# Expert-routing hand-over: filler matmuls on the tensor engine, split first gathers, and a reordered token-residual computation

A Trainium2 kernel in raw Bass, reviewed for correctness before it was run.

## The reference

~~~python
import math
import jax, jax.numpy as jnp
from jax import lax
import numpy as np
D_MODEL = 1024
BATCH = 1
SEQ = 256
DEPTH = 1
MLA_HEADS = 8
MLA_Q_RANK = 384
MLA_KV_RANK = 256
MLA_NOPE = 64
MLA_ROPE = 32
MLA_V = 64
MLA_SCALE = 1.0 / math.sqrt(MLA_NOPE + MLA_ROPE)
ROPE_THETA = 10000.0
FOX_HEADS = 8
FOX_DIM = 64
FOX_SCALE = 1.0 / math.sqrt(FOX_DIM)
D_FF = 2816
CONV_WIDTH = 3
BLOCK_Q = 128
EPS = 1e-6
N_ADA = 6
IN_SPLITS = (
    MLA_Q_RANK,
    MLA_KV_RANK,
    MLA_ROPE,
    FOX_HEADS * FOX_DIM,
    FOX_HEADS * FOX_DIM,
    FOX_HEADS * FOX_DIM,
    FOX_HEADS,
    D_MODEL,
    D_MODEL,
)
D_IN = sum(IN_SPLITS)
IN_OFFSETS = tuple(int(v) for v in np.cumsum(IN_SPLITS)[:-1])
def rmsnorm(x, g):
    xf = x.astype(jnp.float32)
    y = xf * lax.rsqrt(jnp.mean(xf * xf, axis=-1, keepdims=True) + EPS)
    return (y * g.astype(jnp.float32)).astype(x.dtype)
def rope(x, positions):
    r = x.shape[-1]
    inv_freq = ROPE_THETA ** (-jnp.arange(0, r, 2, dtype=jnp.float32) / r)
    ang = positions.astype(jnp.float32)[..., None] * inv_freq
    cos = jnp.cos(ang)[:, :, None, :]
    sin = jnp.sin(ang)[:, :, None, :]
    xf = x.astype(jnp.float32)
    x1, x2 = xf[..., : r // 2], xf[..., r // 2:]
    out = jnp.concatenate([x1 * cos - x2 * sin, x2 * cos + x1 * sin], axis=-1)
    return out.astype(x.dtype)
def causal_block_attention(q, k, v, scale, log_cum=None):
    b, s, h, dk = q.shape
    nb = s // BLOCK_Q
    idx = jnp.arange(nb)
    qb = q.reshape(b, nb, BLOCK_Q, h, dk).transpose(1, 0, 2, 3, 4)
    key_pos = jnp.arange(s)
    if log_cum is not None:
        f_keys = log_cum.transpose(0, 2, 1)
        fb = log_cum.reshape(b, nb, BLOCK_Q, h).transpose(1, 0, 2, 3)
        xs = (idx, qb, fb)
    else:
        xs = (idx, qb)
    def one_block(args):
        i, qi = args[0], args[1]
        logits = jnp.einsum('bqhd,bkhd->bhqk', qi, k,
                            preferred_element_type=jnp.float32) * scale
        if log_cum is not None:
            fi = args[2].transpose(0, 2, 1)
            logits = logits + (fi[..., :, None] - f_keys[:, :, None, :])
        q_pos = i * BLOCK_Q + jnp.arange(BLOCK_Q)
        mask = key_pos[None, :] <= q_pos[:, None]
        logits = jnp.where(mask[None, None], logits, -jnp.inf)
        p = jax.nn.softmax(logits, axis=-1)
        return jnp.einsum('bhqk,bkhd->bqhd', p.astype(v.dtype), v)
    out = lax.map(one_block, xs)
    return out.transpose(1, 0, 2, 3, 4).reshape(b, s, h, v.shape[-1])
def hybrid_mixer(h, positions, w_in, q_norm_g, w_uq, kv_norm_g, w_ukv, b_forget,
                 w_o_mla, w_o_fox, w_out):
    b, s, _ = h.shape
    proj = h @ w_in
    cq, ckv, k_rope, fq, fk, fv, f_logit, g_mla, g_fox = jnp.split(proj, IN_OFFSETS, axis=-1)
    q = (rmsnorm(cq, q_norm_g) @ w_uq).reshape(b, s, MLA_HEADS, MLA_NOPE + MLA_ROPE)
    q_nope, q_rope = q[..., :MLA_NOPE], q[..., MLA_NOPE:]
    kv = (rmsnorm(ckv, kv_norm_g) @ w_ukv).reshape(b, s, MLA_HEADS, MLA_NOPE + MLA_V)
    k_nope, v_mla = kv[..., :MLA_NOPE], kv[..., MLA_NOPE:]
    q_rope = rope(q_rope, positions)
    k_rope = rope(k_rope[:, :, None, :], positions)
    q_mla = jnp.concatenate([q_nope, q_rope], axis=-1)
    k_mla = jnp.concatenate(
        [k_nope, jnp.broadcast_to(k_rope, (b, s, MLA_HEADS, MLA_ROPE))], axis=-1)
    o_mla = causal_block_attention(q_mla, k_mla, v_mla, MLA_SCALE).reshape(b, s, MLA_HEADS * MLA_V)
    log_f = jax.nn.log_sigmoid(f_logit.astype(jnp.float32) + b_forget.astype(jnp.float32))
    f_cum = jnp.cumsum(log_f, axis=1)
    o_fox = causal_block_attention(
        fq.reshape(b, s, FOX_HEADS, FOX_DIM), fk.reshape(b, s, FOX_HEADS, FOX_DIM),
        fv.reshape(b, s, FOX_HEADS, FOX_DIM), FOX_SCALE, f_cum).reshape(b, s, FOX_HEADS * FOX_DIM)
    y = jax.nn.sigmoid(g_mla) * (o_mla @ w_o_mla) + jax.nn.sigmoid(g_fox) * (o_fox @ w_o_fox)
    return y @ w_out
def conv_ffn(h, w_up, conv_w, conv_b, w_down):
    s = h.shape[1]
    u = h @ w_up
    up = jnp.pad(u, ((0, 0), (CONV_WIDTH - 1, 0), (0, 0)))
    u = conv_b + sum(conv_w[j] * up[:, j:j + s] for j in range(CONV_WIDTH))
    gate, val = u[..., :D_FF], u[..., D_FF:]
    return (jax.nn.silu(gate) * val) @ w_down
def modulate(hn, shift, scale):
    return hn * (1.0 + scale[:, None, :]) + shift[:, None, :]
def first_inputs(seed: int = 0) -> dict:
    key = jax.random.key(seed)
    ks = jax.random.split(key, 24)
    nrm = lambda k, shape, fan: jax.random.normal(k, shape, jnp.float32) * (fan ** -0.5)
    L = DEPTH
    x = jax.random.normal(ks[0], (BATCH, SEQ, D_MODEL), jnp.float32)
    c = jax.random.normal(ks[1], (BATCH, D_MODEL), jnp.float32)
    offsets = jax.random.randint(ks[2], (BATCH, 1), 0, 4096, dtype=jnp.int32)
    positions = offsets + jnp.arange(SEQ, dtype=jnp.int32)[None, :]
    return {
        "x": x,
        "c": c,
        "positions": positions,
        "w_ada": 0.5 * nrm(ks[3], (L, D_MODEL, N_ADA * D_MODEL), D_MODEL),
        "b_ada": 0.01 * jax.random.normal(ks[4], (L, N_ADA * D_MODEL), jnp.float32),
        "norm_mix_g": 1.0 + 0.1 * jax.random.normal(ks[5], (L, D_MODEL), jnp.float32),
        "w_in": nrm(ks[6], (L, D_MODEL, D_IN), D_MODEL),
        "q_norm_g": 1.0 + 0.1 * jax.random.normal(ks[7], (L, MLA_Q_RANK), jnp.float32),
        "w_uq": nrm(ks[8], (L, MLA_Q_RANK, MLA_HEADS * (MLA_NOPE + MLA_ROPE)), MLA_Q_RANK),
        "kv_norm_g": 1.0 + 0.1 * jax.random.normal(ks[9], (L, MLA_KV_RANK), jnp.float32),
        "w_ukv": nrm(ks[10], (L, MLA_KV_RANK, MLA_HEADS * (MLA_NOPE + MLA_V)), MLA_KV_RANK),
        "b_forget": jax.random.uniform(ks[11], (L, FOX_HEADS), jnp.float32, 1.0, 6.0),
        "w_o_mla": nrm(ks[12], (L, MLA_HEADS * MLA_V, D_MODEL), MLA_HEADS * MLA_V),
        "w_o_fox": nrm(ks[13], (L, FOX_HEADS * FOX_DIM, D_MODEL), FOX_HEADS * FOX_DIM),
        "w_out": nrm(ks[14], (L, D_MODEL, D_MODEL), D_MODEL),
        "norm_ffn_g": 1.0 + 0.1 * jax.random.normal(ks[15], (L, D_MODEL), jnp.float32),
        "w_up": nrm(ks[16], (L, D_MODEL, 2 * D_FF), D_MODEL),
        "conv_w": nrm(ks[17], (L, CONV_WIDTH, 2 * D_FF), CONV_WIDTH),
        "conv_b": 0.01 * jax.random.normal(ks[18], (L, 2 * D_FF), jnp.float32),
        "w_down": nrm(ks[19], (L, D_FF, D_MODEL), D_FF),
        "norm_final_g": 1.0 + 0.1 * jax.random.normal(ks[20], (D_MODEL,), jnp.float32),
    }
def first_block(x, c, positions, w_ada, b_ada, norm_mix_g, w_in, q_norm_g, w_uq, kv_norm_g,
              w_ukv, b_forget, w_o_mla, w_o_fox, w_out, norm_ffn_g, w_up, conv_w, conv_b,
              w_down, norm_final_g):
    c_act = jax.nn.silu(c)
    for l in range(DEPTH):
        ada = c_act @ w_ada[l] + b_ada[l]
        sh_m, sc_m, g_m, sh_f, sc_f, g_f = jnp.split(ada, N_ADA, axis=-1)
        h = modulate(rmsnorm(x, norm_mix_g[l]), sh_m, sc_m)
        mix = hybrid_mixer(h, positions, w_in[l], q_norm_g[l], w_uq[l], kv_norm_g[l], w_ukv[l],
                           b_forget[l], w_o_mla[l], w_o_fox[l], w_out[l])
        x = x + g_m[:, None, :] * mix
        h = modulate(rmsnorm(x, norm_ffn_g[l]), sh_f, sc_f)
        x = x + g_f[:, None, :] * conv_ffn(h, w_up[l], conv_w[l], conv_b[l], w_down[l])
    return rmsnorm(x, norm_final_g)
D_MIX = D_MODEL
D_CONV = D_MIX // 2
D_ATTN = D_MIX - D_CONV
CONV_GROUPS = 8
HEAD_DIM = 64
V_DIM = 2 * HEAD_DIM
N_HEADS = D_ATTN // V_DIM
Q_WIDTH = N_HEADS * 2 * HEAD_DIM
D_IN_2 = 3 * D_CONV + 2 * Q_WIDTH + N_HEADS * V_DIM
Q_BLOCK = 128
N_EXPERT_GROUPS = 4
EXPERTS_PER_GROUP = 8
TOP_K = 2
D_EXPERT = D_MODEL // 2
def rms_norm(x, g):
    xf = x.astype(jnp.float32)
    y = xf * lax.rsqrt(jnp.mean(xf * xf, axis=-1, keepdims=True) + EPS)
    return (y * g.astype(jnp.float32)).astype(x.dtype)
def lambda_init(layer_idx):
    return 0.8 - 0.6 * math.exp(-0.3 * layer_idx)
def causal_depthwise_conv(u, w):
    K = w.shape[0]
    S = u.shape[1]
    up = jnp.pad(u, ((0, 0), (K - 1, 0), (0, 0)))
    y = up[:, 0:S, :] * w[0]
    for k in range(1, K):
        y = y + up[:, k:k + S, :] * w[k]
    return y
def short_conv_group(xc, b_gate, c_gate, conv_w, conv_out_g):
    y = b_gate * causal_depthwise_conv(c_gate * xc, conv_w)
    Bsz, S, _ = y.shape
    yg = y.reshape(Bsz, S, CONV_GROUPS, D_CONV // CONV_GROUPS)
    yg = rms_norm(yg, jnp.ones((D_CONV // CONV_GROUPS,), y.dtype))
    return yg.reshape(Bsz, S, D_CONV) * conv_out_g.astype(y.dtype)
def diff_attention_group(q, k, v, q_norm_g, k_norm_g, lq1, lk1, lq2, lk2, subln_g, lam_init):
    Bsz, S, _ = q.shape
    q = rms_norm(q.reshape(Bsz, S, N_HEADS, 2, HEAD_DIM), q_norm_g) * (HEAD_DIM ** -0.5)
    k = rms_norm(k.reshape(Bsz, S, N_HEADS, 2, HEAD_DIM), k_norm_g)
    v = v.reshape(Bsz, S, N_HEADS, V_DIM)
    qT = q.transpose(0, 2, 3, 1, 4)
    kT = k.transpose(0, 2, 3, 1, 4)
    vT = v.transpose(0, 2, 1, 3)
    lam = (jnp.exp(jnp.sum(lq1.astype(jnp.float32) * lk1.astype(jnp.float32)))
           - jnp.exp(jnp.sum(lq2.astype(jnp.float32) * lk2.astype(jnp.float32)))
           + lam_init)
    key_pos = jnp.arange(S)
    n_blocks = S // Q_BLOCK
    def one_block(i):
        start = i * Q_BLOCK
        qb = lax.dynamic_slice_in_dim(qT, start, Q_BLOCK, axis=3)
        s = jnp.einsum('bhcqd,bhckd->bhcqk', qb, kT).astype(jnp.float32)
        q_pos = start + jnp.arange(Q_BLOCK)
        mask = key_pos[None, :] <= q_pos[:, None]
        s = jnp.where(mask, s, -jnp.inf)
        p = jax.nn.softmax(s, axis=-1)
        a = (p[:, :, 0] - lam * p[:, :, 1]).astype(vT.dtype)
        return jnp.einsum('bhqk,bhkv->bqhv', a, vT)
    out = lax.map(one_block, jnp.arange(n_blocks))
    out = out.transpose(1, 0, 2, 3, 4).reshape(Bsz, S, N_HEADS, V_DIM)
    out = rms_norm(out, subln_g) * (1.0 - lam_init)
    return out.reshape(Bsz, S, D_ATTN)
def hierarchical_moe(h, w_router_group, w_router_expert, w_gate, w_up, w_down):
    T = h.shape[0]
    G, E = N_EXPERT_GROUPS, EXPERTS_PER_GROUP
    p_group = jax.nn.softmax(jnp.einsum('td,dg->tg', h, w_router_group).astype(jnp.float32), axis=-1)
    g_idx = jnp.argmax(p_group, axis=-1)
    g_gate = jnp.max(p_group, axis=-1)
    logits_e = jnp.einsum('td,de->te', h, w_router_expert).astype(jnp.float32).reshape(T, G, E)
    logits_sel = jnp.take_along_axis(logits_e, g_idx[:, None, None], axis=1)[:, 0]
    top_vals, top_idx = lax.top_k(logits_sel, TOP_K)
    top_w = jax.nn.softmax(top_vals, axis=-1)
    exp_w = jnp.sum(jax.nn.one_hot(top_idx, E, dtype=jnp.float32) * top_w[..., None], axis=1)
    comb = (jax.nn.one_hot(g_idx, G, dtype=jnp.float32)[:, :, None]
            * exp_w[:, None, :] * g_gate[:, None, None]).astype(h.dtype)
    y = jnp.zeros_like(h)
    for g in range(G):
        hg = jnp.einsum('td,edf->tef', h, w_gate[g])
        hu = jnp.einsum('td,edf->tef', h, w_up[g])
        act = jax.nn.silu(hg) * hu * comb[:, g, :, None]
        y = y + jnp.einsum('tef,efd->td', act, w_down[g])
    return y
def second_inputs(seed: int = 0) -> dict:
    key = jax.random.key(seed)
    ks = jax.random.split(key, 20)
    f32 = jnp.float32
    G, E, F = N_EXPERT_GROUPS, EXPERTS_PER_GROUP, D_EXPERT
    def nrm(k, shape, scale):
        return jax.random.normal(k, shape, f32) * scale
    return {
        "x": nrm(ks[0], (BATCH, SEQ, D_MODEL), 1.0),
        "attn_norm_g": 1.0 + nrm(ks[1], (DEPTH, D_MODEL), 0.02),
        "w_in": nrm(ks[2], (DEPTH, D_MODEL, D_IN_2), D_MODEL ** -0.5),
        "conv_w": nrm(ks[3], (DEPTH, CONV_WIDTH, D_CONV), CONV_WIDTH ** -0.5),
        "conv_out_g": 1.0 + nrm(ks[4], (DEPTH, D_CONV), 0.02),
        "q_norm_g": 1.0 + nrm(ks[5], (DEPTH, HEAD_DIM), 0.02),
        "k_norm_g": 1.0 + nrm(ks[6], (DEPTH, HEAD_DIM), 0.02),
        "lambda_q1": nrm(ks[7], (DEPTH, HEAD_DIM), 0.1),
        "lambda_k1": nrm(ks[8], (DEPTH, HEAD_DIM), 0.1),
        "lambda_q2": nrm(ks[9], (DEPTH, HEAD_DIM), 0.1),
        "lambda_k2": nrm(ks[10], (DEPTH, HEAD_DIM), 0.1),
        "attn_subln_g": 1.0 + nrm(ks[11], (DEPTH, V_DIM), 0.02),
        "w_out": nrm(ks[12], (DEPTH, D_MIX, D_MODEL), D_MIX ** -0.5),
        "ffn_norm_g": 1.0 + nrm(ks[13], (DEPTH, D_MODEL), 0.02),
        "w_router_group": nrm(ks[14], (DEPTH, D_MODEL, G), D_MODEL ** -0.5),
        "w_router_expert": nrm(ks[15], (DEPTH, D_MODEL, G * E), D_MODEL ** -0.5),
        "w_exp_gate": nrm(ks[16], (DEPTH, G, E, D_MODEL, F), D_MODEL ** -0.5),
        "w_exp_up": nrm(ks[17], (DEPTH, G, E, D_MODEL, F), D_MODEL ** -0.5),
        "w_exp_down": nrm(ks[18], (DEPTH, G, E, F, D_MODEL), F ** -0.5),
    }
def second_block(x, attn_norm_g, w_in, conv_w, conv_out_g, q_norm_g, k_norm_g,
              lambda_q1, lambda_k1, lambda_q2, lambda_k2, attn_subln_g, w_out,
              ffn_norm_g, w_router_group, w_router_expert, w_exp_gate, w_exp_up, w_exp_down):
    Bsz, S, D = x.shape
    split_points = [D_CONV, 2 * D_CONV, 3 * D_CONV,
                    3 * D_CONV + Q_WIDTH, 3 * D_CONV + 2 * Q_WIDTH]
    h = x
    for l in range(DEPTH):
        lam_init = lambda_init(l)
        hn = rms_norm(h, attn_norm_g[l])
        proj = jnp.einsum('bsd,de->bse', hn, w_in[l])
        xc, b_gate, c_gate, q, k, v = jnp.split(proj, split_points, axis=-1)
        y_conv = short_conv_group(xc, b_gate, c_gate, conv_w[l], conv_out_g[l])
        y_attn = diff_attention_group(q, k, v, q_norm_g[l], k_norm_g[l],
                                      lambda_q1[l], lambda_k1[l], lambda_q2[l], lambda_k2[l],
                                      attn_subln_g[l], lam_init)
        mix = jnp.concatenate([y_conv, y_attn], axis=-1)
        h = h + jnp.einsum('bse,ed->bsd', mix, w_out[l])
        hn2 = rms_norm(h, ffn_norm_g[l]).reshape(Bsz * S, D)
        y_ffn = hierarchical_moe(hn2, w_router_group[l], w_router_expert[l],
                                 w_exp_gate[l], w_exp_up[l], w_exp_down[l])
        h = h + y_ffn.reshape(Bsz, S, D)
    return h
def setup_inputs(seed=0):
    out = dict(first_inputs(seed))
    for name, value in second_inputs(seed + 1).items():
        if name != "x":
            out[name + "_2"] = value
    return out
def reference(
    x, c, positions, w_ada, b_ada, norm_mix_g, w_in, q_norm_g, w_uq, kv_norm_g, w_ukv, b_forget,
    w_o_mla, w_o_fox, w_out, norm_ffn_g, w_up, conv_w, conv_b, w_down, norm_final_g,
    attn_norm_g_2, w_in_2, conv_w_2, conv_out_g_2, q_norm_g_2, k_norm_g_2, lambda_q1_2,
    lambda_k1_2, lambda_q2_2, lambda_k2_2, attn_subln_g_2, w_out_2, ffn_norm_g_2,
    w_router_group_2, w_router_expert_2, w_exp_gate_2, w_exp_up_2, w_exp_down_2,
):
    x = first_block(
        x, c, positions, w_ada, b_ada, norm_mix_g, w_in, q_norm_g, w_uq, kv_norm_g, w_ukv,
        b_forget, w_o_mla, w_o_fox, w_out, norm_ffn_g, w_up, conv_w, conv_b, w_down,
        norm_final_g,
    )
    return second_block(
        x, attn_norm_g_2, w_in_2, conv_w_2, conv_out_g_2, q_norm_g_2, k_norm_g_2, lambda_q1_2,
        lambda_k1_2, lambda_q2_2, lambda_k2_2, attn_subln_g_2, w_out_2, ffn_norm_g_2,
        w_router_group_2, w_router_expert_2, w_exp_gate_2, w_exp_up_2, w_exp_down_2,
    )
_drawn_inputs = setup_inputs
def setup_inputs(seed=0):
    import zlib
    import numpy as np
    out = dict(_drawn_inputs(seed))
    spreads = {}
    factors = {'q_norm_g': 3.365,
     'kv_norm_g': 2.671,
     'conv_b': 3.641,
     'q_norm_g_2': 2.728,
     'k_norm_g_2': 3.502,
     'lambda_k2_2': 3.998,
     'conv_out_g_2': 11.115,
     'attn_subln_g_2': 12.358,
     'ffn_norm_g_2': 5.17}
    for name, (base, spread) in spreads.items():
        noise = np.random.default_rng([zlib.crc32(name.encode()), seed]).standard_normal(out[name].shape)
        drawn = base * np.exp(spread * noise) if base else spread * noise
        out[name] = __import__('jax').numpy.asarray(drawn.astype(out[name].dtype))
    for name, factor in factors.items():
        out[name] = (out[name] * factor).astype(out[name].dtype)
    return out
~~~

## The kernel before

This version passed the check below.

Parts that the change does not touch are left out, as marked.

~~~python
import math
from contextlib import ExitStack
import numpy as np
import concourse.bass as bass
from concourse import mybir
F32 = mybir.dt.float32
F32R = mybir.dt.float32r
I32 = mybir.dt.int32
ALU = mybir.AluOpType
ACT = mybir.ActivationFunctionType
AX_X = mybir.AxisListType.X
P = 128
SEQ = 256
TT = SEQ // P
D = 1024
KD = D // P
EPS = 1e-6
NEG = -1e30
Q_RANK, KV_RANK, ROPE = 384, 256, 32
HEADS = 8
NOPE, VDIM, FOXD = 64, 64, 64
QK = NOPE + ROPE
HALF = ROPE // 2
ATT = HEADS * VDIM
MLA_SCALE = 1.0 / math.sqrt(QK)
FOX_SCALE = 1.0 / math.sqrt(FOXD)
D_FF = 2816
FT = D_FF // P
CONV_W = 3
D_CONV = 512
N_HEADS2, HEAD2, V2 = 4, 64, 128
LAM_INIT = 0.8 - 0.6 * math.exp(0.0)
GROUPS, EPG, D_EXP = 4, 8, 512
EXPERTS = GROUPS * EPG
CAP = 64
PER_IT = 4
UP_A = 6
TURNS = EXPERTS // PER_IT
LG = GROUPS + EXPERTS
PAIRS = EXPERTS // 2
UNIT = 8 * D_EXP
FIRST_BANKS = (3, 1, 6, 7)
UNITS = 10
PER_PAIR = 6
PER_PASS = PER_PAIR * PAIRS
Y_PASS = 4 * PAIRS + 2
E_PASS = 2 * PAIRS + 1
SLOT = 8 * 512
RING1 = 3
CHUNK = 2 * 512
CHUNKS = 4
EARLY, TAIL = 7, 8
ROW = {}
# ... lines 54 to 63 left out
N_COLS = _at
XT_BASE = {1: 0, 2: KD, 4: 3 * KD}
SQ_BASE = {0: 0, 1: KD, 2: 2 * KD}
IN_BASE = {0: 0, 1: KD, 3: 2 * KD}
SH_M, SC_M, G_M, SH_F, SC_F, G_F = (i * KD for i in range(6))
# ... lines 69 to 159 left out
def build(nc, t, out):
    ctx = ExitStack()
    sems = {}
    def S(name):
        if name not in sems:
            sems[name] = ctx.enter_context(nc.semaphore(name))
        return sems[name]
    def sb(name, shape, dt=F32):
        return ctx.enter_context(nc.sbuf_tensor(name, shape, dt))
    with ctx:
        ps = ctx.enter_context(nc.psum_tensor("ps", [P, 8, 512], F32))
# ... lines 171 to 174 left out
        with nc.sbuf_tensor("wl", [P, CHUNKS, CHUNK], F32R) as wl:
            pass
        slot6 = sb("slot6", [P, SLOT])
        with nc.sbuf_tensor("wh", [P, CHUNKS, CHUNK], F32R) as wh:
# ... lines 179 to 181 left out
        with nc.sbuf_tensor("hL", [P, KD, SEQ], F32R) as hL, nc.sbuf_tensor("hH", [P, KD, SEQ], F32R) as hH:
            pass
        slot7 = sb("slot7", [P, 2 * KD * SEQ])
        with nc.sbuf_tensor("under_y0", [P, 8 * SEQ], F32), nc.sbuf_tensor("y_tok0", [P, D], F32) as y_tok0:
            pass
        aH = sb("aH", [P, 12, SEQ], F32R)
        with nc.sbuf_tensor("under_y1", [P, 8 * SEQ], F32), nc.sbuf_tensor("y_tok1", [P, D], F32) as y_tok1:
# ... lines 189 to 191 left out
        with nc.sbuf_tensor("eH", [P, D], F32R) as eH, nc.sbuf_tensor("eL", [P, D], F32R) as eL, \
                nc.sbuf_tensor("pick1", [P, TT, 2 * P], F32R) as pick1, nc.sbuf_tensor("pick0", [P, TT, 2 * P], F32R) as pick0:
# ... lines 194 to 196 left out
        with nc.sbuf_tensor("under_pickT", [P, 1536], F32), nc.sbuf_tensor("pickT", [P, SEQ], F32R) as pickT:
# ... lines 198 to 243 left out
        CKQ = Q_RANK + KV_RANK + ROPE
# ... lines 245 to 323 left out
        W = {k: t[k] for k in t}
        items, n_chunk, base_loaded, _ = dense_items()
        IT = {it["name"]: it for it in items}
# ... lines 327 to 331 left out
        GATE_STEPS = [a for a in range(2 * HEADS) if a % 4 != 2]
# ... lines 333 to 337 left out
        UNIT_RING = {3: "bg", 5: "w2o_attn", 7: "w2o_conv"}
# ... lines 339 to 360 left out
        def _(sp):
# ... lines 362 to 412 left out
            for i in range(6):
                tt, cs = i % 2, (slice(0, 512), slice(512, 768), slice(768, 1024))[i // 2]
                sp.wait_ge(S("y_sum"), n * Y_PASS + max(i - 1, 0))
                sp.dma_start(out_v[:, tt, cs], y_tok[tt][:, cs]).then_inc(S("stored"), 16)
            sp.wait_ge(S("stored"), 96)
# ... lines 418 to 473 left out
        def _(act):
# ... lines 475 to 786 left out
            for i in range(4):
                hf, tt = divmod(i, 2)
                cs = slice(512 * hf, 512 * hf + 512)
                act.wait_ge(S("res_turned"), i + 1)
                nc.scalar.activation(hnH[:, tt, cs], ps[:, 4 + 2 * tt + hf, :], ACT.Copy).then_inc(S("hn_high"), 1)
                nc.scalar.activation(y_tok[tt][:, cs], ps[:, 4 + 2 * tt + hf, :], ACT.Copy).then_inc(S("y_sum"), 1)
            act.wait_ge(S("y_sum"), 4)
            for tt in range(TT):
                if tt:
                    act.wait_ge(S("row_sq"), 1)
                nc.scalar.activation(wc[:, 0:D], y_tok[tt][:], ACT.Square, accum_out=ssq[:, tt:tt + 1]).then_inc(S("row_sq"), 1)
            def gather_out(turn, i, bank):
                act.wait_ge(S("gathered"), turn * 4 + (i + 1))
                for kk in range(2):
                    g2 = ROW["ffn_g2"] + 2 * i + kk
# ... lines 802 to 859 left out
        def _(pe):
            def mm(o_, l, r, start, stop):
                return nc.tensor.matmul(o_, l, r, start=start, stop=stop, skip_group_check=True)
            def chunk(name, ci, xh, xl, by_token, banks=None, first=True, last=True, ready=None, between=None):
                it = IT[name]
                n = it["n"]
# ... lines 866 to 892 left out
                ins.then_inc(S("chunk_used"), 1)
            def linear(name, xh, xl, by_token, banks=None, first=True, last=True, ready=None):
                for ci in range(len(IT[name]["chunks"])):
                    chunk(name, ci, xh, xl, by_token, banks, first, last, ready)
# ... lines 897 to 922 left out
            def ada_turn(n):
# ... lines 924 to 926 left out
                ins.then_inc(S("ada_turned"), 1)
            def norm_totals(n, bank, k0=0, k1=KD):
                rows_n = 2 if n == 2 else 1
                for k in range(k0, k1):
                    pe.wait_ge(S("norm_sq"), SQ_BASE[n] + k + 1)
                    for tt in range(TT):
                        ins = mm(ps[:, bank, rows_n * tt:rows_n * tt + rows_n], n_sq[:, k, tt * P:tt * P + P],
                                 gain_sq[:, k, :] if n == 2 else ones[:, 0:1], k == 0 and tt == 0, k == KD - 1)
                if k1 == KD:
                    ins.then_inc(S("norm_sum"), 1)
            def norm_spread(ready, count, src, bank, c0=0):
                pe.wait_ge(S(ready), count)
                for tt in range(TT):
                    ins = mm(ps[:, bank, c0 + tt * P:c0 + tt * P + P], src[:, tt:tt + 1].to_broadcast([P, P]), ident[:],
                             c0 == 0 and tt == 0, True)
                ins.then_inc(S("norm_bc"), 1)
            pe.wait_ge(S("consts"), 1)
            pe.wait_ge(S("c_steps"), 1)
            for k in range(KD):
                ins = mm(ps[:, 2 + k // 4, P * (k % 4):P * (k % 4) + P], cact[:, k:k + 1].to_broadcast([P, P]), ident[:],
                         k % 4 == 0, True)
            ins.then_inc(S("c_steps"), 1)
# ... lines 949 to 953 left out
            def keep_warm(n):
                for _ in range(n):
                    mm(ps[:, IT["cq"]["acc"], 0:P], ones, ident[:], True, True)
            turn_cols(1, 0, 256)
            ada_cols("shift0", 256)
# ... lines 959 to 977 left out
            for j in range(5):
                for tt in range(TT):
                    src = cqkv[:, tt, j * P:j * P + P]
                    ins = nc.tensor.transpose(ps[:, 4 + j // 2, 256 * (j % 2) + P * tt:256 * (j % 2) + P * tt + P], src, ident[:])
                if j % 2 or j == 4:
                    ins.then_inc(S("lat_turned"), 1)
# ... lines 984 to 988 left out
            mm(ps[:, 6, 256:264], tri, logf[:, 0, :], False, True)
            mm(ps[:, 6, 264:272], ones, logf[:, 0, :], False, False)
            mm(ps[:, 6, 264:272], tri, logf[:, 1, :], False, True).then_inc(S("f_cum"), 1)
            for r in (0, 64):
# ... lines 993 to 1007 left out
            for i in range(4):
                for src, bank, sem, free in ((q_tok, 4, "q_turned", "qT_out"), (k_tok, 6, "k_turned", "kT_out")):
                    if i >= 2:
                        pe.wait_ge(S(free), i - 1)
                    for hh in range(2):
                        for tt in range(TT):
                            c0 = 256 * hh + P * tt
                            ins = nc.tensor.transpose(ps[0:QK, bank + i % 2, c0:c0 + P], src[:, tt, 2 * i + hh, :], ident[:])
                    ins.then_inc(S(sem), 1)
            def fox_scores(a):
                if a >= 2:
                    pe.wait_ge(S("att_in"), a)
                for tt, (c0, n) in enumerate(((0, P), (P, 2 * P))):
# ... lines 1021 to 1023 left out
                    for i in range(2):
                        r = slice(64 * i, 64 * i + HEADS)
                        ins = mm(ps[:, 2 + i, c0:c0 + n], ident[r, 64 * i + a + i:64 * i + a + i + 1].to_broadcast([HEADS, P]),
                                 nFT[r, 0:n], False, True)
                        if tt == 1:
# ... lines 1029 to 1038 left out
            def turn(a):
# ... lines 1040 to 1042 left out
                for i, c0 in enumerate((0, P, 2 * P)):
                    ins = nc.tensor.transpose(ps[:, 4, i * P:i * P + P], prob_of(a)[:, c0:c0 + P], ident[:])
                ins.then_inc(S("att_turned"), 1)
            def values(a):
# ... lines 1047 to 1057 left out
            def gate_chunk(i):
                if i and i % 4 == 0:
                    pe.wait_ge(S("gate_out"), 2 * (i // 4) + 2)
                chunk(f"g{1 + i // 4}", i % 4, hH, hL, False)
# ... lines 1062 to 1096 left out
            for m in range(4):
                o_ = ps[:, it["acc"] + m // 2, 256 * (m % 2):256 * (m % 2) + 256]
                for kk in range(2):
                    h = wh[:, c % CHUNKS, kk * it["n"] + m * P:kk * it["n"] + m * P + P]
                    l = wl[:, c % CHUNKS, kk * it["n"] + m * P:kk * it["n"] + m * P + P]
                    mm(o_, h, hH[:, 6 + kk, :], False, False)
                    mm(o_, h, hL[:, 6 + kk, :], False, False)
                    ins = mm(o_, l, hH[:, 6 + kk, :], False, kk == 1)
                if m == 1:
                    ins.then_inc(S("wo_bank"), 1)
# ... lines 1107 to 1127 left out
            for m in range(KD):
                o_ = ps[:, 4 + m // 2, 256 * (m % 2):256 * (m % 2) + 256]
                for kk in range(2):
                    h = wh[:, (it["c0"] + kk) % CHUNKS, m * P:m * P + P]
                    l = wl[:, (it["c0"] + kk) % CHUNKS, m * P:m * P + P]
                    mm(o_, h, aH[:, 8 + kk, :], False, False)
                    mm(o_, h, aL[:, 8 + kk, :], False, False)
                    ins = mm(o_, l, aH[:, 8 + kk, :], False, kk == 1)
                    if m == KD - 1:
                        ins.then_inc(S("chunk_used"), 1)
                if m % 2 and m < KD - 1:
                    ins.then_inc(S("down_bank"), 1)
            in_2 = ("norm_in", [IN_BASE[3] + k + 1 for k in range(KD)])
# ... lines 1141 to 1154 left out
            chunk("xc", 0, hH, hL, False)
            def turn_in(src, bank, sem):
                for i in range(2):
                    for hh in range(2):
                        for tt in range(TT):
                            h = 2 * i + hh
                            ins = nc.tensor.transpose(ps[:, bank + i, 256 * hh + P * tt:256 * hh + P * tt + P],
                                                      src[:, tt, h * P:h * P + P], ident[:])
                    ins.then_inc(S(sem), 1)
            chunk("xc", 1, hH, hL, False)
            pe.wait_ge(S("v2_out"), 2)
            pe.wait_ge(S("lam_steps"), 1)
            mm(ps[:, 0, 0:2], ones, lam[:, 0:2], True, True).then_inc(S("lam_steps"), 1)
            pe.wait_ge(S("qn"), 1)
            pe.wait_ge(S("r12_out"), 1)
# ... lines 1170 to 1184 left out
            def turn2(h):
# ... lines 1186 to 1188 left out
                for i, c0 in enumerate((0, P, 2 * P)):
                    ins = nc.tensor.transpose(ps[:, 4, i * P:i * P + P], prob_of(N1 + 2 * h)[:, c0:c0 + P], ident[:])
                ins.then_inc(S("diff_turned"), 1)
            def turn_o2(h):
# ... lines 1193 to 1195 left out
                for tt in range(TT):
                    ins = nc.tensor.transpose(ps[:, 5 - h % 2, P * tt:P * tt + P], o2[:, tt, h * P:h * P + P], ident[:])
                ins.then_inc(S("o2_turned"), 1)
            def values2(h):
# ... lines 1200 to 1239 left out
            for m in (4, 5, 6, 7, 0, 1, 2, 3):
                if m == 0:
                    pe.wait_ge(S("cy_ready"), 2)
                cs = slice(m * P, m * P + P)
                o_ = ps[:, m // 2, 256 * (m % 2):256 * (m % 2) + 256]
                mm(o_, wh[:, c % CHUNKS, cs], aH[:, 4, :], m % 2 == 0, False)
                mm(o_, wh[:, c % CHUNKS, cs], aL[:, 4, :], False, False)
                ins = mm(o_, wl[:, c % CHUNKS, cs], aH[:, 4, :], False, False)
            ins.then_inc(S("chunk_used"), 1)
            o_in = ("mix_low", [1, 2, 3, 4])
# ... lines 1250 to 1253 left out
            for tt in range(TT):
                for m in range(4):
                    c0 = 8 * tt + 2 * m
                    ins = mm(ps[:, 6, c0:c0 + 2], csq[:, m, tt * P:tt * P + P], half_ind[:], tt == 0 and m == 0, True)
            ins.then_inc(S("cv_sum"), 1)
            turn_o2(3)
            chunk("w2o_attn", 2, aH[:, 4:8], aL[:, 4:8], False, 0, True, False, o_in)
            pe.wait_ge(S("cv_rstd"), 1)
            for m in range(4):
                for tt in range(TT):
                    for g in range(2):
                        c0 = 8 * tt + 2 * m + g
                        ins = mm(ps[64 * g:64 * g + 64, 6 + m // 2, 256 * (m % 2) + P * tt:256 * (m % 2) + P * tt + P],
                                 rstd[:, c0:c0 + 1].to_broadcast([P, 64]), ident[:], tt == 0 and m % 2 == 0, True)
            ins.then_inc(S("cv_bc"), 1)
            chunk("w2o_attn", 3, aH[:, 4:8], aL[:, 4:8], False, 0, True, False, o_in)
            for ci in range(3):
                chunk("w2o_conv", ci, aH, aL, False, 0, False, True, ("mix_low", [5, 6, 7, 8]))
            def router(k):
                pe.wait_ge(S("xT_ready"), XT_BASE[4] + max(k + 1, 2))
                for tt in range(TT):
                    ins = mm(lg[:, tt, :], xT[:, k, tt * P:tt * P + P], wr[:, k, :], k == 0 and tt == 0, k == KD - 1)
                return ins
            def turn_res(i):
                hf, tt = divmod(i, 2)
                for j in range(4):
                    ins = nc.tensor.transpose(ps[:, 4 + 2 * tt + hf, j * P:j * P + P],
                                              xT[:, 4 * hf + j, tt * P:tt * P + P], ident[:])
                ins.then_inc(S("res_turned"), 1)
            pe.wait_ge(S("router_scaled"), 1)
            pe.wait_ge(S("mixF"), 4)
            it = IT["w2o_conv"]
            c = it["c0"] + 3
            pe.wait_ge(S("chunk_low"), c + 1)
            pe.wait_ge(S("mix_low"), 8)
            for m in range(KD):
                cs = slice(m * P, m * P + P)
                o_ = ps[:, m // 2, 256 * (m % 2):256 * (m % 2) + 256]
                mm(o_, wh[:, c % CHUNKS, cs], aH[:, 3, :], False, False)
                mm(o_, wh[:, c % CHUNKS, cs], aL[:, 3, :], False, False)
                ins = mm(o_, wl[:, c % CHUNKS, cs], aH[:, 3, :], False, True)
                if m % 2:
                    ins.then_inc(S("chunk_used" if m == KD - 1 else "w2o_bank"), 1)
                if m in (3, 5):
                    router(m - 3)
                    router(m - 2)
            for k in range(4, KD):
                ins = router(k)
            ins.then_inc(S("logits"), 1)
            for i in range(4):
                turn_res(i)
            pe.wait_ge(S("sel"), 1)
            s0, s1 = (sel[:, tt].rearrange("p g e -> p (g e)") for tt in range(TT))
            mm(ps[:, 2, 0:32], tri_r, s0, True, True)
            mm(ps[:, 2, 32:64], ones_r, s0, False, False)
            mm(ps[:, 2, 32:64], tri_r, s1, False, True)
            mm(ps[0:1, 2, 64:96], ones_r[:, 0:1], s0, False, False)
            mm(ps[0:1, 2, 64:96], ones_r[:, 0:1], s1, False, True).then_inc(S("places"), 1)
            def gather(parity, i, bank):
                pick = pick_in[parity]
                for kk in range(2):
                    k = 2 * i + kk
                    o_ = ps[:, bank, 256 * kk:256 * kk + 256]
                    for tt in range(TT):
                        mm(o_, hnH[:, tt, k * P:k * P + P], pick[:, tt, :], kk == 0 and tt == 0, False)
                        ins = mm(o_, hnL[:, tt, k * P:k * P + P], pick[:, tt, :], False, tt == TT - 1)
                ins.then_inc(S("gathered"), 1)
            def slots_of(parity, r, pair):
                pick = pick_in[parity].bitcast(F32)
                for tt in range(TT):
                    mm(ps[:, 5, 256:259], pick[:, tt, P * r:P * r + P], comb[:, tt, pair, :], tt == 0, tt == TT - 1)
                for tt in range(TT):
                    ins = nc.tensor.transpose(ps[:, 5, P * tt:P * tt + P], pick[:, tt, P * r:P * r + P], ident[:])
                ins.then_inc(S("pick_turned"), 1)
            def gate_or_up(p, part, q):
                for half in range(2):
                    u = PER_PAIR * q + 2 * part + half
                    pe.wait_ge(*unit_loaded(u, p))
                    w = unit(u)
                    for kk in range(4):
                        k = 4 * half + kk
                        if part == 0 and q % 2 == 0 and k % 2 == 0:
                            pe.wait_ge(S("xg_out"), p * (4 * TURNS) + (2 * q + k // 2 + 1))
                        for j in range(2):
                            c0 = 64 * (2 * (q % 2) + j)
                            ins = mm(ps[64 * j:64 * j + 64, part, :], xg[:, k, c0:c0 + 64],
                                     w[:, 2048 * j + 512 * kk:2048 * j + 512 * kk + 512], k == 0, k == KD - 1)
                    ins.then_inc(S("unit_used"), 1)
            def put(tt, c0, n, bank):
                mm(ps[:, bank, 0:n], pickT[:, P * tt:P * tt + P], eH[:, c0:c0 + n], True, False)
                mm(ps[:, bank, 0:n], pickT[:, P * tt:P * tt + P], eL[:, c0:c0 + n], False, True).then_inc(S("e_put"), 1)
            pe.wait_ge(S("npass_ready"), 1)
            n = pe.value_load(npass[0:1, 0:1], min_val=1, max_val=SEQ // CAP)
            with pe.Fori(0, n) as p:
                pe.wait_ge(S("pick_half"), p * (2 * TURNS) + 2)
                for i in range(4):
                    if i % 2 == 0:
                        pe.wait_ge(S("hn_low"), i + 2)
                    gather(0, i, FIRST_BANKS[i])
                for q in range(PAIRS):
                    pair = p * PAIRS + q
                    turn, parity = p * TURNS + (q // 2 + 1), (q // 2 + 1) % 2
                    y_sum = p * Y_PASS + 4 * q
                    filled = q % 2 and q < PAIRS - 1
                    gate_or_up(p, 0, q)
                    if q == 0:
                        pe.wait_ge(S("sel"), 2)
                        slots_of(0, 0, 0)
                    gate_or_up(p, 1, q)
                    def put_last(half):
                        for i in (range(0, 2), range(2, 4))[half]:
                            hf, tt = divmod(i, 2)
                            put(tt, 512 * hf, 512, (3, 4, 6, 7)[i])
                    if q:
                        pe.wait_ge(S("e_low"), p * E_PASS + 2 * q)
                        pe.wait_ge(S("pickT_out"), pair)
                        if q >= 2:
                            pe.wait_ge(S("y_sum"), y_sum)
                        put_last(0)
                        if filled:
                            put_last(1)
                    pe.wait_ge(S("e_act"), pair + 1)
                    for f in range(4):
                        ins = nc.tensor.transpose(ps[:, 2, f * P:f * P + P], eact[:, f * P:f * P + P], ident[:])
                    ins.then_inc(S("e_turned"), 1)
                    if q and not filled:
                        put_last(1)
                    if filled:
                        pe.wait_ge(S("pickT_out"), pair + 1)
                        pe.wait_ge(S("pick_half"), turn * 2 + 2)
                        slots_of(parity, 0, q + 1)
                        for i in range(2):
                            pe.wait_ge(S("y_sum"), y_sum + (i + 3))
                            gather(parity, i, 6 + i)
                    for hf in range(2):
                        u = PER_PAIR * q + 4 + hf
                        if hf == 0:
                            pe.wait_ge(S("e_actT"), pair + 1)
                        if q:
                            pe.wait_ge(S("y_sum"), y_sum + (hf + 1))
                        if u == PER_PASS - 1:
                            break
# ... lines 1396 to 1401 left out
                        ins.then_inc(S("unit_used"), 1)
                        if q % 2 == 0 and hf == 0:
                            pe.wait_ge(S("pickT_out"), pair + 1)
                            slots_of((q // 2) % 2, 1, q + 1)
                        if filled:
                            pe.wait_ge(S("xg_out"), turn * 4 + (hf + 1))
                            gather(parity, 2 + hf, 6 + hf)
                for quarter in range(2):
                    if quarter == 0:
# ... lines 1411 to 1419 left out
                    if quarter == 0:
                        pe.wait_ge(S("e_low"), p * E_PASS + (2 * PAIRS - 1))
                        pe.wait_ge(S("pickT_out"), p * PAIRS + PAIRS)
                        for tt in range(TT):
                            put(tt, 0, 512, tt)
                pe.wait_ge(S("y_sum"), p * Y_PASS + (4 * PAIRS))
                for quarter in range(2):
                    pe.wait_ge(S("e_low"), p * E_PASS + (2 * PAIRS + quarter))
                    for tt in range(TT):
                        put(tt, 512 + 256 * quarter, 256, (6, 7, 3, 5)[2 * quarter + tt])
                pe.wait_ge(S("y_sum"), p * Y_PASS + (Y_PASS + 4))
        @block.vector
        def _(dve):
            chain = [0]
            V = nc.vector
# ... lines 1435 to 1448 left out
            def mean_sq(dst, src, width, sem):
                V.tensor_scalar(dst, src, 1.0 / width, EPS, ALU.mult, ALU.add).then_inc(S(sem), 1)
            def norm_mean(n, count, bank):
                rows_n = 2 if n == 2 else 1
                dve.wait_ge(S("norm_sum"), count)
                cols = ps[:, bank, 0:rows_n * TT].rearrange("p (t r) -> p r t", t=TT)
                mean_sq(ms[:, 0:TT], cols[:, 0, :], D, "norm_ms")
                return cols
            def norm_apply(n, bc, scale, shift, between=None):
                def low(k):
# ... lines 1459 to 1465 left out
                for k in range(KD):
                    V.scalar_tensor_tensor(out=n_t[:, k, :], in0=xT[:, k, :], scalar=scale[:, k:k + 1], in1=bc,
                                           op0=ALU.mult, op1=ALU.mult).then_inc(S("norm_t"), 1)
                    if k >= 2:
                        low(k - 2)
                    if k == 4 and between is not None:
                        between()
                low(KD - 2)
# ... lines 1474 to 1525 left out
            def cols_out(i, c0, n, name, at):
# ... lines 1527 to 1529 left out
                m = 4 * (n // P)
                return V.tensor_tensor(adaT[:, at:at + m].rearrange("p (q s) -> p q s", q=4),
                                       ps[:, 6, c0:c0 + n].rearrange("p (s q r) -> p q s r", s=n // P, q=4)[:, :, :, 0],
                                       colT[:, ROW["b_ada"] + at:ROW["b_ada"] + at + m].rearrange("p (q s) -> p q s", q=4),
# ... lines 1534 to 1692 left out
            for a in range(N1):
# ... lines 1694 to 1696 left out
                if a in GATE_STEPS:
                    split_gate(split, GATE_STEPS.index(a) + CHUNKS - 1)
                if a >= 3 and a % 2 == 1:
                    o_low((a - 3) // 2)
            split("of1", 1)
# ... lines 1702 to 1737 left out
            for i in range(2):
                if i == 0:
                    done("wo0")
                for j in range(4):
                    if i and j == 0:
                        dve.wait_ge(S("wo_bank"), 1)
                    elif i and j == 2:
                        done("wo1")
                    residual(4 * i + j, ps[:, IT[f"wo{i}"]["acc"] + j // 2, 256 * (j % 2):256 * (j % 2) + 256],
# ... lines 1747 to 1963 left out
                V.tensor_tensor(aL[:, m, :], cy[:, m, :], aH[:, m, :].bitcast(F32), ALU.subtract).then_inc(S("mix_low"), 1)
            split("w2o_conv", 2)
            V.tensor_copy(eL[:, 640:640 + 2 * P], tri_ones[:]).then_inc(S("mixF"), 1)
            for m in range(KD):
                if m == KD - 2:
                    done("w2o_conv")
                elif m % 2 == 0:
                    dve.wait_ge(S("w2o_bank"), m // 2 + 1)
                V.tensor_tensor(xT[:, m, :], ps[:, m // 2, 256 * (m % 2):256 * (m % 2) + 256], xT[:, m, :], ALU.add)\
                    .then_inc(S("xT_ready"), 1)
            def low_tokens(i):
                hf, tt = divmod(i, 2)
                cs = slice(512 * hf, 512 * hf + 512)
                dve.wait_ge(S("hn_high"), i + 1)
                dve.wait_ge(S("y_sum"), i + 1)
                V.tensor_tensor(hnL[:, tt, cs], y_tok[tt][:, cs], hnH[:, tt, cs].bitcast(F32), ALU.subtract)\
                    .then_inc(S("hn_low"), 1)
            gl = lg[:, :, 0:GROUPS]
            def wide(v, n):
                return v.unsqueeze(2).to_broadcast([P, TT, n])
            dve.wait_ge(S("logits"), 1)
            link(V.tensor_reduce(gmax, gl, AX_X, ALU.max))
            link(V.tensor_tensor(gtmp, gl, wide(gmax, GROUPS), ALU.is_equal))
            link(V.tensor_tensor(gtmp, gtmp, desc[:, 0:GROUPS].unsqueeze(1).to_broadcast([P, TT, GROUPS]), ALU.mult))
            link(V.tensor_reduce(wm, gtmp, AX_X, ALU.max))
            link(V.tensor_tensor(goh, gtmp, wide(wm, GROUPS), ALU.is_equal))
            gw = goh.unsqueeze(3).to_broadcast([P, TT, GROUPS, EPG])
            link(V.tensor_tensor(gprod, lg[:, :, GROUPS:LG].rearrange("p t (g e) -> p t g e", g=GROUPS), gw, ALU.mult))
            link(V.tensor_reduce(lsel, gprod.rearrange("p t g e -> p t e g"), AX_X, ALU.add))
            link(V.tensor_tensor(beats, lsel.unsqueeze(2).to_broadcast([P, TT, EPG, EPG]),
                                 lsel.unsqueeze(3).to_broadcast([P, TT, EPG, EPG]), ALU.is_gt))
            link(V.tensor_tensor(beats, beats, later[:].unsqueeze(1).to_broadcast([P, TT, EPG, EPG]), ALU.mult))
            V.tensor_reduce(lost, beats, AX_X, ALU.add)
            link(V.tensor_reduce(kept, beats.rearrange("p t a b -> p t b a"), AX_X, ALU.add))
            link(V.scalar_tensor_tensor(out=lost, in0=lost, scalar=float(EPG - 2), in1=kept, op0=ALU.add, op1=ALU.subtract))
            desc_b = desc[:].unsqueeze(1).to_broadcast([P, TT, EPG])
            link(V.tensor_tensor(etmp, lost, desc_b, ALU.is_lt))
            V.tensor_tensor(sel, etmp.unsqueeze(2).to_broadcast([P, TT, GROUPS, EPG]), gw, ALU.mult).then_inc(S("sel"), 1)
            V.tensor_tensor(gtmp, gl, wide(gmax, GROUPS), ALU.subtract).then_inc(S("g_shift"), 1)
            for i in range(2):
                low_tokens(i)
            dve.wait_ge(S("places"), 1)
            for tt in range(TT):
                ins = V.tensor_tensor(posm[:, tt, 0:EXPERTS], ps[:, 2, 32 * tt:32 * tt + 32],
                                      sel[:, tt].rearrange("p g e -> p (g e)").bitcast(F32), ALU.mult)
            link(ins)
            link(V.tensor_reduce(npass_f[0:1, 0:1], ps[0:1, 2, 64:96], AX_X, ALU.max))
            link(V.tensor_scalar(npass[0:1, 1:2], npass_f[0:1, 0:1], float(CAP - 1), None, ALU.add))
            V.tensor_scalar(npass[0:1, 0:1], npass[0:1, 1:2], int(math.log2(CAP)), None, ALU.arith_shift_right)\
                .then_inc(S("npass_ready"), 1)
            def pick_tokens(e0, parity):
                for tt in range(TT):
                    V.tensor_tensor(pick_in[parity][:, tt, :].rearrange("p (e s) -> p e s", e=PER_IT),
                                    slot_no[:].unsqueeze(1).to_broadcast([P, PER_IT, CAP]),
                                    posm[:, tt, e0:e0 + PER_IT].unsqueeze(2).to_broadcast([P, PER_IT, CAP]), ALU.is_equal)\
                        .then_inc(S("pick_half"), 1)
            pick_tokens(0, 0)
            for i in range(2, 4):
                low_tokens(i)
            dve.wait_ge(S("row_sq"), 2)
            mean_sq(ms[:, 0:TT], ssq[:, 0:TT], D, "norm_ms")
            V.scalar_tensor_tensor(out=oh1, in0=lost, scalar=2.0, in1=desc_b, op0=ALU.add, op1=ALU.is_equal)
            link(V.scalar_tensor_tensor(out=oh2, in0=lost, scalar=1.0, in1=desc_b, op0=ALU.add, op1=ALU.is_equal))
            V.tensor_reduce(m1, lsel, AX_X, ALU.max)
            link(V.tensor_tensor(l2, oh2, lsel, ALU.mult))
            link(V.tensor_reduce(m2, l2, AX_X, ALU.add))
            V.tensor_tensor(ed, m2, m1, ALU.subtract).then_inc(S("e_shift"), 1)
            dve.wait_ge(S("norm_rstd"), 5)
            for tt in range(TT):
                V.tensor_copy(comb[:, tt, :, 2], rstd[:, tt:tt + 1].to_broadcast([P, PAIRS]))
            dve.wait_ge(S("g_exp"), 1)
            link(V.tensor_reduce(gsum, gexp, AX_X, ALU.add))
            link(V.reciprocal(ggate, gsum))
            link(V.tensor_tensor(ggate, ggate, rstd[:, 0:TT], ALU.mult))
            dve.wait_ge(S("e_exp"), 1)
            link(V.tensor_scalar(w1, ed_e, 1.0, None, ALU.add))
            link(V.reciprocal(w1, w1))
            link(V.tensor_tensor(w2, ed_e, w1, ALU.mult))
            V.tensor_tensor(oh1, oh1, wide(w1, EPG), ALU.mult)
            link(V.tensor_tensor(oh2, oh2, wide(w2, EPG), ALU.mult))
            link(V.tensor_tensor(oh1, oh1, oh2, ALU.add))
            link(V.tensor_tensor(oh1, oh1, wide(ggate, EPG), ALU.mult))
            for tt in range(TT):
                ins = V.tensor_tensor(comb[:, tt].rearrange("p (g a) c -> p g a c", g=GROUPS)[:, :, :, 0:2],
                                      oh1[:, tt].rearrange("p (a c) -> p a c", c=2).unsqueeze(1)
                                      .to_broadcast([P, GROUPS, EPG // 2, 2]),
                                      goh[:, tt].unsqueeze(2).unsqueeze(3).to_broadcast([P, GROUPS, EPG // 2, 2]), ALU.mult)
            ins.then_inc(S("sel"), 1)
            dve.wait_ge(S("y_sum"), 4)
            dve.wait_ge(S("npass_ready"), 1)
            n = dve.value_load(npass[0:1, 0:1], min_val=1, max_val=SEQ // CAP)
            with dve.Fori(0, n) as p:
                def add_put(at, tt, c0, n, bank):
                    v = y_tok[tt][:, c0:c0 + n]
                    dve.wait_ge(S("e_put"), p * Y_PASS + (at + 1))
                    dve.wait_ge(S("y_sum"), p * Y_PASS + (at + 1))
                    V.tensor_tensor(v, v, ps[:, bank, 0:n], ALU.add).then_inc(S("y_sum"), 1)
                def low_out(at, c0, n, bank):
                    dve.wait_ge(S("e_high"), p * E_PASS + (at + 1))
                    cs = slice(c0, c0 + n)
                    V.tensor_tensor(eL[:, cs], ps[:, bank, 0:n], eH[:, cs].bitcast(F32), ALU.subtract).then_inc(S("e_low"), 1)
                for q in range(PAIRS):
                    pair = p * PAIRS + q
# ... lines 2067 to 2071 left out
                    if q:
                        for i in range(4):
                            hf, tt = divmod(i, 2)
                            add_put(4 * q - 4 + i, tt, 512 * hf, 512, (3, 4, 6, 7)[i])
                    if q % 2 == 0 and q < PAIRS - 2:
                        turn = q // 2 + 1
                        dve.wait_ge(S("pick_turned"), pair + 1)
# ... lines 2079 to 2092 left out
def kernel(**inputs):
# ... lines 2094 to 2097 left out
    def flat(name):
        if name == "w_ada_T":
            return given["w_ada"].reshape(given["w_ada"].shape[-2:]).T
        return given[name].reshape(given[name].shape[-2:])
    def by_row(a, width=P):
        return np.ascontiguousarray(a).reshape(-1, width)
    lam_rows = np.zeros((4, P), np.float32)
    for j, name in enumerate(("lambda_q1_2", "lambda_k1_2", "lambda_q2_2", "lambda_k2_2")):
# ... lines 2106 to 2108 left out
    rows += [by_row(np.tile(given[name].reshape(-1), 2)) for name in ("q_norm_g_2", "k_norm_g_2")]
    rows += [lam_rows, by_row(given["conv_w"]), by_row(given["conv_b"]), by_row(given["c"])]
    router = np.concatenate([flat("w_router_group_2"), flat("w_router_expert_2")], axis=1).reshape(KD, P, LG)
    cols = np.concatenate([np.concatenate(rows, axis=0).T, np.tile(given["b_forget"].reshape(1, HEADS), (P, 1)),
# ... lines 2113 to 2130 left out
    t = {name: nc.dram_tensor(name, a.shape, mybir.dt.from_np(a.dtype), kind="ExternalInput").ap() for name, a in feeds.items()}
    out = nc.dram_tensor("out", (SEQ, D), F32, kind="ExternalOutput").ap()
    build(nc, t, out)
    nc.finalize()
    res = run_bass_kernel_spmd(nc, [feeds], core_ids=[0])
    return res.results[0]["out"].reshape(1, SEQ, D)
~~~

## The change

The change keeps TensorE busy and shortens its wait before the expert loop. Short runs of dummy matmuls into an idle PSUM bank fill the time while the vector engine works out the routing. The gather of token rows is split into a high-part half and a low-part half, so that the high halves start as soon as ScalarE has written `hnH`. On VectorE only the first low-part tile is computed before the slot positions; the other three follow the first `pick_tokens`.

~~~diff
--- before.py
+++ after.py
@@ -1301,24 +1301,31 @@
                 ins = router(k)
             ins.then_inc(S("logits"), 1)
             for i in range(4):
                 turn_res(i)
+            def stay_awake(n):
+                for _ in range(n):
+                    mm(ps[:, 3, 0:P], ones, ident[:], True, True)
+            stay_awake(6)
             pe.wait_ge(S("sel"), 1)
             s0, s1 = (sel[:, tt].rearrange("p g e -> p (g e)") for tt in range(TT))
             mm(ps[:, 2, 0:32], tri_r, s0, True, True)
             mm(ps[:, 2, 32:64], ones_r, s0, False, False)
             mm(ps[:, 2, 32:64], tri_r, s1, False, True)
             mm(ps[0:1, 2, 64:96], ones_r[:, 0:1], s0, False, False)
             mm(ps[0:1, 2, 64:96], ones_r[:, 0:1], s1, False, True).then_inc(S("places"), 1)
-            def gather(parity, i, bank):
+            stay_awake(7)
+            def gather_part(parity, i, bank, tokens, first):
                 pick = pick_in[parity]
                 for kk in range(2):
                     k = 2 * i + kk
-                    o_ = ps[:, bank, 256 * kk:256 * kk + 256]
                     for tt in range(TT):
-                        mm(o_, hnH[:, tt, k * P:k * P + P], pick[:, tt, :], kk == 0 and tt == 0, False)
-                        ins = mm(o_, hnL[:, tt, k * P:k * P + P], pick[:, tt, :], False, tt == TT - 1)
-                ins.then_inc(S("gathered"), 1)
+                        ins = mm(ps[:, bank, 256 * kk:256 * kk + 256], tokens[:, tt, k * P:k * P + P], pick[:, tt, :],
+                                 first and kk == 0 and tt == 0, not first and tt == TT - 1)
+                return ins
+            def gather(parity, i, bank):
+                gather_part(parity, i, bank, hnH, True)
+                gather_part(parity, i, bank, hnL, False).then_inc(S("gathered"), 1)
             def slots_of(parity, r, pair):
                 pick = pick_in[parity].bitcast(F32)
                 for tt in range(TT):
                     mm(ps[:, 5, 256:259], pick[:, tt, P * r:P * r + P], comb[:, tt, pair, :], tt == 0, tt == TT - 1)
@@ -1345,12 +1352,16 @@
             pe.wait_ge(S("npass_ready"), 1)
             n = pe.value_load(npass[0:1, 0:1], min_val=1, max_val=SEQ // CAP)
             with pe.Fori(0, n) as p:
                 pe.wait_ge(S("pick_half"), p * (2 * TURNS) + 2)
-                for i in range(4):
-                    if i % 2 == 0:
-                        pe.wait_ge(S("hn_low"), i + 2)
-                    gather(0, i, FIRST_BANKS[i])
+                for two in (range(0, 2), range(2, 4)):
+                    pe.wait_ge(S("hn_high"), two[1] + 1)
+                    pe.wait_ge(S("y_sum"), two[1] + 1)
+                    for i in two:
+                        gather_part(0, i, FIRST_BANKS[i], hnH, True)
+                    pe.wait_ge(S("hn_low"), two[1] + 1)
+                    for i in two:
+                        gather_part(0, i, FIRST_BANKS[i], hnL, False).then_inc(S("gathered"), 1)
                 for q in range(PAIRS):
                     pair = p * PAIRS + q
                     turn, parity = p * TURNS + (q // 2 + 1), (q // 2 + 1) % 2
                     y_sum = p * Y_PASS + 4 * q
@@ -1999,10 +2010,9 @@
             desc_b = desc[:].unsqueeze(1).to_broadcast([P, TT, EPG])
             link(V.tensor_tensor(etmp, lost, desc_b, ALU.is_lt))
             V.tensor_tensor(sel, etmp.unsqueeze(2).to_broadcast([P, TT, GROUPS, EPG]), gw, ALU.mult).then_inc(S("sel"), 1)
             V.tensor_tensor(gtmp, gl, wide(gmax, GROUPS), ALU.subtract).then_inc(S("g_shift"), 1)
-            for i in range(2):
-                low_tokens(i)
+            low_tokens(0)
             dve.wait_ge(S("places"), 1)
             for tt in range(TT):
                 ins = V.tensor_tensor(posm[:, tt, 0:EXPERTS], ps[:, 2, 32 * tt:32 * tt + 32],
                                       sel[:, tt].rearrange("p g e -> p (g e)").bitcast(F32), ALU.mult)
@@ -2017,9 +2027,9 @@
                                     slot_no[:].unsqueeze(1).to_broadcast([P, PER_IT, CAP]),
                                     posm[:, tt, e0:e0 + PER_IT].unsqueeze(2).to_broadcast([P, PER_IT, CAP]), ALU.is_equal)\
                         .then_inc(S("pick_half"), 1)
             pick_tokens(0, 0)
-            for i in range(2, 4):
+            for i in range(1, 4):
                 low_tokens(i)
             dve.wait_ge(S("row_sq"), 2)
             mean_sq(ms[:, 0:TT], ssq[:, 0:TT], D, "norm_ms")
             V.scalar_tensor_tensor(out=oh1, in0=lost, scalar=2.0, in1=desc_b, op0=ALU.add, op1=ALU.is_equal)
~~~

## The check

The check is the build for the chip, then a run in the instruction-level simulator with its race detector on. The run must end, and the outputs must be finite and agree with the reference within bounds. The ways it can end:

A. it passes
B. a data race: two accesses to the same memory (SBUF, PSUM or DRAM) that nothing orders, a PSUM bank conflict among them
C. a semaphore race: a wait that different increments can meet, or an increment or clear that is not ordered with a wait and can change what the wait sees
D. deadlock or hang: instructions wait on each other for ever, whether the build finds the cycle, the simulator stops, or the run times out
E. NaN or inf turns up in an output or on the way
F. wrong values: finite, but they differ from the reference by more than the check allows
G. a read of memory that was never written or still holds another tile's data, or an access out of bounds
H. the build refuses the kernel: no space, an operand or instruction that the hardware rules do not allow, or a check of the builder such as low-precision accumulation
I. the chip stops the program with an error

## The review, before the run

**Filler matmuls, bank 3.** `stay_awake` writes `ps[:, 3, 0:P]` with start=True.
- The bank last held w2o_conv outputs m = 6 and 7, which VectorE reads in the residual add that increments `xT_ready`.
- `router(7)` waits for `XT_BASE[4] + 8` = 32, the last of those adds. It precedes `turn_res` and both filler runs in PE order, so the reads are finished.
- During the fillers ScalarE reads banks 4 to 7. VectorE reads bank 2 and `lg`.
- The definition of `lg` is not shown. The wait `max(k + 1, 2)` fits bank 0. Bank 3 is impossible, because w2o_conv still accumulates there when `router(0)` runs.
- Nobody reads the filler result. The first gather into bank 3 opens with start=True on the same engine, so it replaces the filler values.

**Filler operands.** `ident` is used later as well. `ones` had its last PE use earlier, and `tri_ones` is copied to `eL` before routing. If hidden lines overlay `tri_ones` with a routing buffer, PE would race with that write. Nothing shown does so, and `keep_warm` already uses the same operands. This is the place that deserves the least trust.

**Split gather, written bits.** The high part sets start only at `first and kk == 0 and tt == 0`.
- This clears the whole bank. The kk = 1 columns then overwrite on first touch and add afterwards, and the low part adds to both halves. The Trainium skill's PSUM page describes this idiom.
- Banks 3 and 1 are open together, as are 6 and 7, but each is a separate zero region.
- The stop on kk = 0 comes before the last adds on kk = 1. The w2o_conv tail already does the same within one bank.
- The reordered sum is harmless, because each pick column has at most one 1.

**First gathers, ordering.** `two[1] + 1` is 2, then 4.
- `hnH` tiles 0 and 1 are ready at `hn_high` ≥ 2, and all four at 4.
- Banks 6 and 7 are still read by ScalarE's second copy, which increments `y_sum`. The wait `y_sum` ≥ 4 closes that before the high part of i = 2 and 3 writes them. Waiting on `hn_high` alone would not have been enough.
- Low parts wait for `hn_low` ≥ 2, then 4, as many as before.
- `pick_half` ≥ 2 and `npass_ready` precede every gather.

**Semaphore counts.** `gathered` still rises four times per turn, in the order 0 to 3, each after that bank's low part, so `gather_out` sees complete sums.
- `y_sum` gets 4 increments from ScalarE. VectorE adds to it only after its own `wait_ge(S("y_sum"), 4)`, so the new waits have no ambiguous increment.
- In later passes `y_sum` is already at least 70, and `hn_high` and `hn_low` stay at 4. The waits pass at once.
- Reuse of banks 3, 1, 6 and 7 in pass p+1 is covered by the unchanged closing wait `p * Y_PASS + (Y_PASS + 4)`.

**VectorE order.** `low_tokens(0)` runs before `places`; tiles 1 to 3 run after `pick_tokens(0, 0)`.
- They wait only on ScalarE, which needs `res_turned`. PE issues that before waiting on `sel`, so there is no cycle.
- `row_sq` and `norm_ms` keep their order.
- `posm` is still followed by `link(ins)` before `pick_tokens` reads it. The moved tiles feed no VectorE instruction.

**Gathers inside the loop.** They keep their waits and one increment each. Both halves are issued back to back, and `hnL` is complete after the first four gathers.

**Shapes and build.** Slices and dtypes match the former calls. `range` objects index correctly, and fp32 filler matmuls of 128 columns are already in the kernel.

Chances: A 0.91, B 0.04, C 0.01, D 0.01, E 0.005, F 0.01, G 0.005, H 0.01, I 0.00.

Forecast: A

## The result

The version passed the check. It also gave the right result on a Trainium2 chip.

## An earlier try

An earlier version of this change failed with a data race:

~~~text
RaceCondition: Single-core race (core 0)
READ(aH) without proper synchronization with prior op WRITE(aH) which is Activation instruction #444, but this READ is only synchronized with Activation instructions through #443.
Prior Instruction I-1714 : ACT Activation wait:S[res_turned]>=2 out=[dt.float32r@aH_set+1024:[[3072, 128], [1, 512]]] in=[dt.float32@ps_set+3072:[[4096, 128], [1, 512]], 0, 1, 0] func=ActivationFunctionType.Copy  update:S[hn_high]++1
Current Instruction I-6695 :  PE Matmult out=[dt.float32@ps_set+1536:[[4096, 128], [1, 256]]] in=[dt.float32r@pick0_set+256:[[512, 128], [1, 256]], dt.float32r@aH_set+1024:[[3072, 128], [1, 128]]] start_tensor_calc=False stop_tensor_calc=False tile_size=(128, 128) tile_position=(0, 0) 
~~~

From that version to this one:

~~~diff
--- before.py
+++ after.py
@@ -1348,18 +1348,20 @@
                     ins.then_inc(S("unit_used"), 1)
             def put(tt, c0, n, bank):
                 mm(ps[:, bank, 0:n], pickT[:, P * tt:P * tt + P], eH[:, c0:c0 + n], True, False)
                 mm(ps[:, bank, 0:n], pickT[:, P * tt:P * tt + P], eL[:, c0:c0 + n], False, True).then_inc(S("e_put"), 1)
             pe.wait_ge(S("npass_ready"), 1)
             n = pe.value_load(npass[0:1, 0:1], min_val=1, max_val=SEQ // CAP)
             with pe.Fori(0, n) as p:
                 pe.wait_ge(S("pick_half"), p * (2 * TURNS) + 2)
                 for two in (range(0, 2), range(2, 4)):
+                    pe.wait_ge(S("hn_high"), two[1] + 1)
+                    pe.wait_ge(S("y_sum"), two[1] + 1)
                     for i in two:
                         gather_part(0, i, FIRST_BANKS[i], hnH, True)
                     pe.wait_ge(S("hn_low"), two[1] + 1)
                     for i in two:
                         gather_part(0, i, FIRST_BANKS[i], hnL, False).then_inc(S("gathered"), 1)
                 for q in range(PAIRS):
                     pair = p * PAIRS + q
                     turn, parity = p * TURNS + (q // 2 + 1), (q // 2 + 1) % 2
                     y_sum = p * Y_PASS + 4 * q
~~~

## Which parts matter

Each of these was run through the same check:

- the change without its part at lines 1349 to 1352 (from `for i in range(4):`) of the kernel before: passed the check

## Why

**Reads of `hnH` by the first gathers.** This was the fragile place, and the earlier try decides it.
- In the kernel before, `pe.wait_ge(S("hn_low"), i + 2)` stood ahead of every first gather. `hn_low` is raised by `low_tokens`, which itself waits for `hn_high` and `y_sum`. That one wait therefore ordered PE behind ScalarE's copies as well.
- The split moves the high part ahead of the `hn_low` wait, so the inherited order is lost.
- The race names a matmul writing `ps_set+1536`, which is bank 3, with operands at `pick0_set+256` and `aH_set+1024`. That is `i` = 0, `kk` = 0, `tt` = 1.
- The write it races with reads `ps_set+3072`, bank 6, after `res_turned` ≥ 2. That is the `hnH` copy of tile 1.
- ScalarE issues two copies per tile. The last one PE was ordered behind (#443) is therefore the `y_tok` copy of tile 0. This fits `low_tokens(0)`, the only call left ahead of `pick_tokens(0, 0)`, reaching PE through `pick_half`.
- The passing version adds `pe.wait_ge(S("hn_high"), two[1] + 1)` and the same wait on `y_sum`, with values 2 and 4. Gather 0 reads both token halves (tiles 0 and 1), so 2 is the right count; a count of 1 would leave tile 1 open.

With lines 1349 to 1352 left in their old form, the rest of the change also passed. The old `hn_low` waits of 2 and 4 still cover the moved `low_tokens` calls, and the fillers need nothing from the split.

**Banks 6 and 7.** The high parts of `i` = 2 and 3 write these banks. ScalarE's copies read bank 6 for tile 1 and bank 7 for tile 3. The fourth `hn_high` comes before the last `y_tok` copy, which still reads bank 7. `y_sum` ≥ 4 comes after it. By the code, `hn_high` alone would leave that read open (not run).

**Accumulation bits.** `first and kk == 0 and tt == 0` starts the bank once. By the PSUM page of the Trainium skill, a start clears the bits of the whole bank in the quadrants it writes, here all four, so the `kk` = 1 columns overwrite at first touch and everything later adds. A second start at `kk` = 1 would have been harmless in the old order, where the `kk` = 0 half was already complete. In the split order the low part would then overwrite the `kk` = 0 high part (not run).

**Filler bank.** `router(7)` waits for `XT_BASE[4] + 8`, the last residual add, so VectorE's reads of bank 3 are done before `stay_awake(6)`. During `stay_awake(7)` VectorE reads bank 2. The first gather into bank 3 starts it afresh on the same engine.

**Counts over passes.** `gathered` still rises once per `i`, after the low part. `Y_PASS` is 66, so at pass 1 `y_sum` has reached 70, and `hn_high` and `hn_low` remain at 4; the new waits pass at once. The closing `y_sum` wait of each pass orders the reuse of the banks.

**Not settled.** The two new waits were added together. ScalarE raises `y_sum` for a tile after `hn_high` for that tile, so the `y_sum` wait might suffice alone (not run). No timing is shown.

## On a chip

The version gave the right result on a Trainium2 chip. The simulator pass leaves open whether the filler matmuls do their job: the TensorE page of the Trainium skill ties the array's clock to recent activity, and no timing of this kernel is shown.

## The review in hindsight

The forecast was right. The step that decided it is under "First gathers, ordering": "`hnH` tiles 0 and 1 are ready at `hn_high` ≥ 2, and all four at 4", with `y_sum` ≥ 4 for banks 6 and 7. The earlier try lacked exactly these waits and raced on `hnH`.

The ranking of trust went by what the left-out lines might hold. "This is the place that deserves the least trust" was said of the operands of the fillers, while the fragile place was the gather now running ahead of `hn_low`. The review did not say that the old `hn_low` wait had been carrying the order behind ScalarE through `low_tokens`. The two `dve.wait_ge` lines there show it.

## What to carry to other kernels

When work is moved ahead of a wait, list every producer and every reader that the wait covered through another engine, and, for each whose memory it touches, give the moved work a wait that covers it, unless one still ahead of it already does. Here `hn_low` stood for ScalarE's copies as well as VectorE's subtraction, and the earlier try raced on the copy. When one accumulation is split into passes over a bank, keep a single start for that bank in each 32-partition quadrant written, on the first matmul issued there: a start clears the written bits of the whole bank in the quadrants it writes, not only of the columns written.
